# A change to a kernel

A Trainium2 kernel in Tile for eight cores. Each change is traced through the code before it is run; then its result is given, and at the end why.

## The inputs

From the reference program:

~~~python
D_MODEL = 1024
BATCH = 1
SEQ = 256
DEPTH = 2
N_MIXERS = 2
N_HEADS = 16
HEAD_DIM = D_MODEL // N_HEADS
D_ATTN = N_HEADS * HEAD_DIM
DILATED_GROUPS = ((128, 1), (512, 4), (2048, 16))
N_GROUPS = len(DILATED_GROUPS)
BLOCK = 128
D_FF = 7 * D_MODEL // 2
N_EXPERTS = 8
TOP_K = 2
RMS_EPS = 1e-6
kernel_name = 'hybrid_dilated_stickbreaking_moe'
_drawn_inputs = setup_float32
def setup_float32(seed: int = 0) -> dict:
    key = jax.random.key(0)
    ks = jax.random.split(key, 14)
    n_a = (DEPTH + 1) // 2
    n_b = DEPTH // 2
    def w(k, shape, fan_in):
        return jax.random.normal(k, shape, jnp.float32) * (fan_in ** -0.5)
    return {
        'x': jax.random.normal(ks[0], (BATCH, SEQ, D_MODEL), jnp.float32),
        'mix_norm': 1.0 + 0.02 * jax.random.normal(ks[1], (DEPTH, D_MODEL), jnp.float32),
        'ffn_norm': 1.0 + 0.02 * jax.random.normal(ks[2], (DEPTH, D_MODEL), jnp.float32),
        'dil_w_in': w(ks[3], (n_a, D_MODEL, N_GROUPS * 3 * D_ATTN), D_MODEL),
        'dil_w_out': w(ks[4], (n_a, D_ATTN, D_MODEL), D_ATTN),
        'sb_w_qkv': w(ks[5], (n_b, D_MODEL, 3 * D_ATTN), D_MODEL),
        'sb_w_out': w(ks[6], (n_b, D_ATTN, D_MODEL), D_ATTN),
        'ffn_w_gate_up': w(ks[7], (n_a, D_MODEL, 2 * D_FF), D_MODEL),
        'ffn_w_down': w(ks[8], (n_a, D_FF, D_MODEL), D_FF),
        'moe_w_router': w(ks[9], (n_b, D_MODEL, N_EXPERTS), D_MODEL),
        'moe_w_gate_up': w(ks[10], (n_b, N_EXPERTS, D_MODEL, 2 * D_FF), D_MODEL),
        'moe_w_down': w(ks[11], (n_b, N_EXPERTS, D_FF, D_MODEL), D_FF),
        'final_norm': 1.0 + 0.02 * jax.random.normal(ks[12], (D_MODEL,), jnp.float32),
    }
def setup_float32(seed=0):
    import zlib
    import numpy as np
    out = dict(_drawn_inputs(seed))
    spreads = {}
    factors = {}
    for name, (base, spread) in spreads.items():
        noise = np.random.default_rng([zlib.crc32(name.encode()), seed]).standard_normal(out[name].shape)
        drawn = base * np.exp(spread * noise) if base else spread * noise
        out[name] = __import__('jax').numpy.asarray(drawn.astype(out[name].dtype))
    for name, factor in factors.items():
        out[name] = (out[name] * factor).astype(out[name].dtype)
    return out
def setup_inputs():
    return {k: jnp.asarray(v).astype(jnp.bfloat16) for k, v in setup_float32(0).items()}
~~~

## The kernel

This version passes the check below.

~~~python
import numpy as np
import ml_dtypes
from concourse import mybir
import concourse.bass as bass
BF = mybir.dt.bfloat16
F32 = mybir.dt.float32
I32 = mybir.dt.int32
AF = mybir.ActivationFunctionType
OP = mybir.AluOpType
AX = mybir.AxisListType
ALL = [list(range(8))]
NEG = -1e30
EPS = 1e-6
def input_shard_spec():
    m = ("core_a", "core_b", "hbm")
    return {
        "moe_w_gate_up": (None, m, None, None),
        "moe_w_down": (None, m, None, None),
        "dil_w_out": (None, m, None),
        "sb_w_out": (None, m, None),
        "ffn_w_down": (None, m, None),
    }
def _consts():
    bf = ml_dtypes.bfloat16
    i = np.arange(128)
    ident = np.eye(128, dtype=np.float32)
    maskT = np.where(i[:, None] < i[None, :], 0.0, NEG).astype(np.float32)
    ntri = np.where(i[:, None] >= i[None, :], -1.0, 0.0).astype(np.float32)
    none_ = -np.ones((128, 128), np.float32)
    mean = np.full((128, 128), 1.0 / 1024, np.float32)
    ones = np.ones((128, 128), np.float32)
    sut = np.where(i[:, None] < i[None, :], 1.0, 0.0).astype(np.float32)
    cst = np.stack([ident, maskT, ntri, none_, mean, ones, sut], 1).astype(bf)
    sl = 2.0 ** (-8.0 * np.arange(1, 17) / 16)
    mb = np.zeros((8, 128, 2, 2, 3, 128), np.float32)
    for o in range(2):
        rel = o * 128 + i[:, None] - i[None, :]
        for g, dil in enumerate((1, 4, 16)):
            ok = (rel >= 0) & (rel % dil == 0)
            if g == 0:
                ok &= rel <= 128
            for hd in range(16):
                mb[hd // 2, :, hd % 2, o, g] = np.where(ok, -sl[hd] * rel, NEG)
    mb = mb.reshape(8 * 128, 2 * 2 * 384).astype(bf)
    onehot = np.zeros((8, 128, 8), np.float32)
    for e in range(8):
        onehot[e, :, e] = 1
    onehot = onehot.reshape(1024, 8)
    iota = np.broadcast_to(np.arange(256, dtype=np.float32), (128, 256)).copy()
    return cst, mb, onehot, iota
def kernel(tc, ins, outs):
    nc = tc.nc
    out = outs[0]
    V, S, T, G = nc.vector, nc.scalar, nc.tensor, nc.gpsimd
    ET = mybir.EngineType
    cst_np, mb_np, oh_np, iota_np = _consts()
    cst_d = nc.inline_tensor(cst_np)
    mb_d = nc.inline_tensor(mb_np)
    oh_d = nc.inline_tensor(oh_np)
    iota_d = nc.inline_tensor(iota_np)
    pid = nc.sync.partition_id()
    with tc.sbuf_pool(name="w", bufs=1) as W, tc.sbuf_pool(name="s", bufs=1) as P:
        x = ins["x"]
        class Region:
            def __init__(self, m, nm):
                self.t = W.tile([128, 4096], BF, name=f"{nm}{m}", tag=f"wg{m}")
                self.o = 0
            def cut(self, shape, dt=BF):
                n = int(np.prod(shape[1:])) * (2 if dt == F32 else 1)
                ap = self.t[0:shape[0], self.o:self.o + n]
                self.o += n
                assert self.o <= 4096
                if dt == F32:
                    ap = ap.bitcast(F32)
                if len(shape) == 3:
                    ap = ap.rearrange("p (a b) -> p a b", a=shape[1])
                if len(shape) == 4:
                    ap = ap.rearrange("p (a b c) -> p a b c", a=shape[1], b=shape[2])
                return ap
        Z7, Z8, Z9, Z10, Z11, Z12, Z13 = (Region(m, "z") for m in range(7, 14))
        xt = Z13.cut([128, 2, 1024])
        xn = Z13.cut([128, 2, 1024])
        hnT = Z12.cut([128, 8, 256])
        junk = Z12.cut([128, 1024])
        xo = Z12.cut([128, 1024])
        prs = [Z11.cut([128, 3, 384]) for _ in range(2)]
        mb = Z11.cut([128, 2, 2, 384])
        yT = Z11.cut([128, 256])
        pts = [Z10.cut([128, 3, 384]) for _ in range(2)]
        kT = Z10.cut([128, 3, 256])
        dgs = [Z10.cut([128, 2, 128]) for _ in range(2)]
        qA, qB = (Z9.cut([128, 3, 256]) for _ in range(2))
        vA, vB = (Z9.cut([128, 2, 3, 128]) for _ in range(2))
        kS, vS, yT2 = (Z9.cut([128, 256]) for _ in range(3))
        zms = [Z8.cut([128, 384], F32) for _ in range(2)]
        zxs, sps, ats = ([Z8.cut([128, 384]) for _ in range(2)] for _ in range(3))
        hid = Z7.cut([112, 4, 256])
        fsg = [Z7.cut([112, 256], F32) for _ in range(4)]
        idt = P.tile([128, 128], BF, name="idt")
        cst = P.tile([128, 6, 128], BF, name="cst")
        graw = P.tile([128, 128], BF, name="graw")
        oh = P.tile([128, 8], F32, name="oh")
        iota = P.tile([128, 256], F32, name="iota")
        wr16 = P.tile([128, 8, 8], BF, name="wr16")
        slab0 = W.tile([128, 7, 1024], BF, name="slab0", tag="sl0")
        slab1 = W.tile([128, 2, 8, 448], BF, name="slab1", tag="sl1")
        slab2 = W.tile([128, 7, 1024], BF, name="slab2", tag="sl2")
        slab3 = W.tile([128, 7, 1024], BF, name="slab3", tag="sl3")
        def win(g, q):
            c = q * 3 + g
            sl = slab0[:, c, :] if c < 7 else slab2[:, c - 7, :]
            return sl.rearrange("p (k c) -> p k c", k=8)
        wo = slab2[:, 2, :]
        fd = slab2[0:112, 3:7, :]
        fgu = slab1
        def sqkv(q):
            return slab3[:, q, :].rearrange("p (k c) -> p k c", k=8)
        so = slab3[:, 3, :]
        V.memset(xo[:], 0.0)
        V.memset(graw[:], 0.0)
        SYNC = mybir.DependencyInfo(mybir.DependencyClass.Sync, mybir.DependencyReason.DATA)
        def dma(**kw):
            return tc.keep_in_program_order(nc.sync.dma_start(**kw))
        def act_set(name):
            tc.keep_in_program_order(S.preload_act_table_set(name))
        LNEXP, SILU = "natural_log_exp_and_others", "silu_and_others"
        act_set(LNEXP)
        for b in range(2):
            dma(out=xt[:, b, :], in_=x[0, b * 128:(b + 1) * 128, :])
        dma(out=idt[:], in_=cst_d[:, 0, :])
        dma(out=graw[0:16, :], in_=ins["mix_norm"].rearrange("l (f p) -> (l f) p", p=128))
        dma(out=graw[16:32, :], in_=ins["ffn_norm"].rearrange("l (f p) -> (l f) p", p=128))
        dma(out=graw[32:40, :], in_=ins["final_norm"].rearrange("(f p) -> f p", p=128))
        w_in = ins["dil_w_in"]
        def load_win(g, q):
            dma(out=win(g, q), in_=w_in[0, :, bass.ds(pid * 128 + (g * 3072 + q * 1024), 128)].rearrange("(k p) c -> p k c", p=128))
        for g in range(3):
            for q in range(2):
                load_win(g, q)
        dma(out=mb[:], in_=mb_d[bass.ds(pid * 128, 128), :].rearrange("p (h o f) -> p h o f", h=2, o=2))
        for g in range(3):
            load_win(g, 2)
        dma(out=wo, in_=ins["dil_w_out"][0, :, :])
        dma(out=xo[0:32, :], in_=x[0, bass.ds(pid * 32, 32), :])
        dma(out=cst[:], in_=cst_d[:, 1:7, :])
        wgu = ins["ffn_w_gate_up"]
        for kh in range(2):
            for u in range(2):
                dma(out=fgu[:, u, kh * 4:(kh + 1) * 4, :],
                    in_=wgu[0, kh * 512:(kh + 1) * 512, bass.ds(pid * 448 + u * 3584, 448)].rearrange("(k p) c -> p k c", p=128))
        dma(out=fd, in_=ins["ffn_w_down"][0, :, :].rearrange("(j p) f -> p j f", p=112))
        wq, mw, md = ins["sb_w_qkv"], ins["moe_w_gate_up"], ins["moe_w_down"]
        stream = []
        for q in (1, 0, 2):
            stream.append((1.46, lambda q=q: dma(
                out=sqkv(q), in_=wq[0, :, bass.ds(pid * 128 + q * 1024, 128)].rearrange("(k p) c -> p k c", p=128))))
        stream.append((0.8, lambda: dma(out=so, in_=ins["sb_w_out"][0, :, :])))
        stream.append((0.5, lambda: [
            dma(out=oh[:], in_=oh_d[bass.ds(pid * 128, 128), :]),
            dma(out=iota[:], in_=iota_d[:, :]),
            dma(out=wr16[:], in_=ins["moe_w_router"][0, :, :].rearrange("(k p) e -> p k e", p=128))][0]))
        wg = {}
        def ld_wg(m, u, kh):
            if m not in wg:
                wg[m] = W.tile([128, 2, 8, 256], BF, name=f"wg{m}", tag=f"wg{m}")
            return dma(out=wg[m][:, u, kh * 4:(kh + 1) * 4, :],
                       in_=mw[0, 0, kh * 512:(kh + 1) * 512, u * 3584 + m * 256:u * 3584 + (m + 1) * 256].rearrange("(k p) c -> p k c", p=128))
        for m in range(14):
            for u in range(2):
                for kh in range(2):
                    stream.append((0.8, lambda m=m, u=u, kh=kh: ld_wg(m, u, kh)))
        wd = {}
        def ld_wd(m, kq):
            if m not in wd:
                wd[m] = W.tile([128, 28, 256], BF, name=f"wd{m}", tag=f"sl{m}")
            return dma(out=wd[m][:, kq * 7:(kq + 1) * 7, :],
                       in_=md[0, 0, kq * 896:(kq + 1) * 896, m * 256:(m + 1) * 256].rearrange("(k p) c -> p k c", p=128))
        for m in range(4):
            for kq in range(4):
                stream.append((1.4, lambda m=m, kq=kq: ld_wd(m, kq)))
        def pump(us, after=None):
            first = True
            while stream and us > 0:
                t, th = stream.pop(0)
                d = th()
                if first and after is not None:
                    tc.add_manual_dep(d.ins, after.ins.name, SYNC)
                first = False
                us -= t
        maskT, ntri, none_, mean, ones, sut = (cst[:, j, :] for j in range(6))
        ident = idt[:]
        hT = P.tile([128, 8, 32], F32, name="hT")
        gT = P.tile([128, 5, 8], F32, name="gT")
        ev = [P.tile([128, 8, 256], BF, name=f"ev{j}") for j in range(2)]
        rs = P.tile([128, 8, 256], BF, name="rs")
        part = P.tile([128, 8, 256], BF, name="part")
        hn16 = [P.tile([128, 256], BF, name=f"hn16_{j}") for j in range(2)]
        xtok = P.tile([32, 1024], BF, name="xtok")
        xall = ev[0][:].rearrange("p (b r) f -> p b (r f)", b=2)
        gate = P.tile([32, 8], F32, name="gate")
        gall = P.tile([128, 2, 8], F32, name="gall")
        yfin = xtok
        yall = ev[1][:].rearrange("p (b r) f -> p b (r f)", b=2)
        eps = P.tile([128, 1], F32, name="eps")
        G.memset(eps[:], EPS)
        G.memset(qA[64:128], 0.0)
        G.memset(qB[0:64], 0.0)
        G.memset(vA[:, :, :, 64:128], 0.0)
        G.memset(vB[:, :, :, 0:64], 0.0)
        sgs = [P.tile([128, 256], F32, name=f"msg{i}") for i in range(2)]
        for i in range(2):
            G.memset(sgs[i][:], 0.0)
        last = {}
        def rms_rstd(outt, ms):
            n = outt.shape[0]
            tmp = P.tile(list(outt.shape), F32, name="rtmp", tag="rtmp", bufs=2)
            last["ln"] = S.activation(tmp[:], ms, AF.Ln, bias=eps[0:n])
            last["rstd"] = S.activation(outt, tmp[:], AF.Exp, scale=-0.5)
        def add_res(r):
            V.tensor_tensor(out=hT[:].rearrange("p f t -> p (f t)"), in0=hT[:].rearrange("p f t -> p (f t)"), in1=r, op=OP.add)
        def owner_norm(ps_pool, gi, out16):
            sq = P.tile([128, 8, 32], BF, name=f"sq{gi}", tag="sq")
            V.tensor_tensor(out=sq[:], in0=hT[:], in1=hT[:], op=OP.mult)
            hg = P.tile([128, 8, 32], F32, name=f"hg{gi}", tag="hg")
            G.tensor_tensor(out=hg[:], in0=hT[:], in1=gT[:, gi, :].unsqueeze(2).to_broadcast([128, 8, 32]), op=OP.mult)
            ms = ps_pool.tile([128, 512], F32, name=f"ms{gi}", tag="mm")
            for f in range(8):
                T.matmul(ms[:, 0:32], mean, sq[:, f, :], start=(f == 0), stop=(f == 7))
            rstd = P.tile([128, 32], F32, name=f"rstd{gi}", tag="rstd")
            rms_rstd(rstd[:], ms[:, 0:32])
            V.tensor_tensor(out=out16.rearrange("p (f t) -> p f t", f=8), in0=hg[:],
                            in1=rstd[:].unsqueeze(1).to_broadcast([128, 8, 32]), op=OP.mult)
        def evac(i, o, inn):
            return V.tensor_copy(o, inn) if i % 2 == 0 else S.copy(o, inn)
        def put_part(ps_pool, lhs, rhs, nk, part_t):
            evs = []
            for j in range(4):
                ps = ps_pool.tile([128, 512], F32, name="po", tag="mm")
                for ff in range(2):
                    f = 2 * j + ff
                    for k in range(nk):
                        T.matmul(ps[:, ff * 256:(ff + 1) * 256], lhs(k, f), rhs(k), start=(k == 0), stop=(k == nk - 1))
                dst = part_t.rearrange("p s (f t) -> p f s t", f=8)[:, 2 * j:2 * j + 2]
                evs.append(evac(j, dst, ps[:].rearrange("p (f s t) -> p f s t", f=2, s=8)))
            return evs
        ss = P.tile([128, 2], F32, name="ss")
        rs0 = P.tile([128, 2], F32, name="rs0")
        for b in range(2):
            S.activation(junk[:], xt[:, b, :], AF.Square, scale=1.0 / 32, accum_out=ss[:, b:b + 1])
            rms_rstd(rs0[:, b:b + 1], ss[:, b:b + 1])
            V.tensor_scalar(out=xn[:, b, :], in0=xt[:, b, :], scalar1=rs0[:, b:b + 1], scalar2=None, op0=OP.mult)
        with tc.psum_pool(name="pt", bufs=1) as PT:
            gps = PT.tile([128, 128], BF, name="gps")
            T.transpose(gps[:], graw[:], ident)
            V.tensor_copy(gT[:], gps[:, 0:40].rearrange("p (a f) -> p a f", a=5))
            for f in range(8):
                tp = PT.tile([128, 256], BF, name="tp", tag="tp", bufs=4)
                for b in range(2):
                    T.transpose(tp[:, b * 128:(b + 1) * 128], xn[:, b, f * 128:(f + 1) * 128], ident)
                if f % 2 == 0:
                    V.tensor_scalar(out=hnT[:, f, :], in0=tp[:], scalar1=gT[:, 0, f:f + 1], scalar2=None, op0=OP.mult)
                else:
                    S.activation(hnT[:, f, :], tp[:], AF.Copy, scale=gT[:, 0, f:f + 1])
        shared = [rs[:]] + [e[:] for e in ev] + [gall[:]]
        with tc.collective(replica_groups=ALL, shared_outs=shared, sems=9) as cc:
            sems = list(cc.sems)
            def exchange_sum(j, pool):
                inc = cc.remote_dma_broadcast_einops(rs[:], part[:], remote_sem=sems[j], rearrange="R p S f -> S p R f")
                cc.wait_inc(sems[j], inc, acquire=[rs[:]])
                ps = pool.tile([128, 512], F32, name="rsum", tag="mm")
                for r in range(8):
                    T.matmul(ps[:, 0:256], ident, rs[:, r, :], start=(r == 0), stop=(r == 7))
                add_res(ps[:, 0:256])
            def all_gather(j, dst, src, pat, sizes=None):
                inc = cc.remote_dma_broadcast_einops(dst, src, remote_sem=sems[j], repeat=pat, sizes=sizes)
                cc.wait_inc(sems[j], inc, acquire=[dst])
            with tc.psum_pool(name="pa", bufs=1) as PA:
                for g in range(3):
                    for q in range(2):
                        ps = PA.tile([128, 512], F32, name="qk", tag="mm", bufs=2)
                        for k in range(8):
                            T.matmul(ps[:, 0:256], win(g, q)[:, k, :], hnT[:, k, :], start=(k == 0), stop=(k == 7))
                        if q == 0:
                            V.tensor_scalar(out=qA[0:64, g, :], in0=ps[0:64, 0:256], scalar1=0.125, scalar2=None, op0=OP.mult)
                            S.activation(qB[64:128, g, :], ps[64:128, 0:256], AF.Copy, scale=0.125)
                        else:
                            evac(g, kT[:, g, :], ps[:, 0:256])
                sc = []
                for h in range(2):
                    qh = (qA, qB)[h]
                    s_ = PA.tile([128, 3, 512], F32, name="sc", tag="sc", bufs=2)
                    for bank, (o, qb, kb) in enumerate(((0, 0, 0), (1, 1, 0), (0, 1, 1))):
                        T.matmul(s_[:, bank, 0:384], ident, mb[:, h, o, :], start=True, stop=False)
                        for g in range(3):
                            T.matmul(s_[:, bank, g * 128:(g + 1) * 128], qh[:, g, qb * 128:(qb + 1) * 128],
                                     kT[:, g, kb * 128:(kb + 1) * 128], start=False, stop=(g == 2))
                    sc.append(s_)
                for b in range(2):
                    ps = PA.tile([128, 512], F32, name="vps", tag="mm", bufs=2)
                    for g in range(3):
                        for k in range(8):
                            T.matmul(ps[:, g * 128:(g + 1) * 128], hnT[:, k, b * 128:(b + 1) * 128], win(g, 2)[:, k, :],
                                     start=(k == 0), stop=(k == 7))
                    pv = ps[:, 0:384].rearrange("p (g c) -> p g c", g=3)
                    V.tensor_copy(vA[:, b, :, 0:64], pv[:, :, 0:64])
                    S.copy(vB[:, b, :, 64:128], pv[:, :, 64:128])
                for h in range(2):
                    s_ = sc[h]
                    nmx = P.tile([128, 2], F32, name=f"nmx{h}")
                    z = P.tile([128, 2], F32, name=f"z{h}")
                    rz = P.tile([128, 2], F32, name=f"rz{h}")
                    pr, dg = prs[h], dgs[h]
                    for j, bk in enumerate((slice(0, 1), slice(1, 3))):
                        V.tensor_reduce(out=nmx[:, j:j + 1], in_=s_[:, bk, 0:384], axis=AX.XY, op=OP.max, negate=True)
                        S.activation(pr[:, bk, :], s_[:, bk, 0:384], AF.Exp, bias=nmx[:, j:j + 1], accum_out=z[:, j:j + 1])
                        V.reciprocal(rz[:, j:j + 1], z[:, j:j + 1])
                        V.tensor_scalar(out=dg[:, j, :], in0=ident, scalar1=rz[:, j:j + 1], scalar2=None, op0=OP.mult)
                    tp = PA.tile([128, 3, 512], F32, name="ptp", tag="sc", bufs=2)
                    pt = pts[h]
                    for g in range(3):
                        for bank in range(3):
                            T.matmul(tp[:, g, bank * 128:(bank + 1) * 128], pr[:, bank, g * 128:(g + 1) * 128],
                                     dg[:, min(bank, 1), :], start=True, stop=True)
                        evac(g + h, pt[:, g, :], tp[:, g, 0:384])
                yps = PA.tile([128, 512], F32, name="yps", tag="mm", bufs=2)
                for h in range(2):
                    vh = (vA, vB)[h]
                    for g in range(3):
                        T.matmul(yps[:, 0:256], vh[:, 0, g, :], pts[h][:, g, 0:256], start=(h == 0 and g == 0), stop=False)
                        T.matmul(yps[:, 128:256], vh[:, 1, g, :], pts[h][:, g, 256:384], start=False, stop=(h == 1 and g == 2))
                V.tensor_copy(yT[:], yps[:, 0:256])
            with tc.psum_pool(name="pb", bufs=4) as PB:
                e = put_part(PB, lambda k, f: wo[:, f * 128:(f + 1) * 128], lambda k: yT[:], 1, part[:])
                for f in range(8):
                    tp = PB.tile([128, 256], BF, name="tpo", tag="zt", bufs=4)
                    T.transpose(tp[:, 0:128], xo[:, f * 128:(f + 1) * 128], ident)
                    V.tensor_copy(hT[:, f, :], tp[:, 0:32])
                pump(2.5, e[0])
                exchange_sum(0, PB)
                owner_norm(PB, 2, hn16[0][:])
                act_set(SILU)
                pump(7, last["rstd"])
                all_gather(4, ev[0][:], hn16[0][:], "R p f -> S p R f")
                rhs0 = ev[0][:].rearrange("p r (f t) -> p f r t", f=8)
                for j in range(4):
                    gu = PB.tile([112, 2, 256], F32, name="gu", tag="mm")
                    for u in range(2):
                        for k in range(8):
                            T.matmul(gu[:, u, :], fgu[:, u, k, j * 112:(j + 1) * 112], rhs0[:, k], start=(k == 0), stop=(k == 7))
                    sg = fsg[j]
                    S.activation(sg[:], gu[:, 0, :], AF.Silu)
                    V.tensor_tensor(out=hid[:, j, :], in0=sg[:], in1=gu[:, 1, :], op=OP.mult)
                e = put_part(PB, lambda k, f: fd[:, k, f * 128:(f + 1) * 128], lambda k: hid[:, k, :], 4, part[:])
                pump(2.5, e[1])
                act_set(LNEXP)
                exchange_sum(1, PB)
                owner_norm(PB, 1, hn16[1][:])
                pump(7, last["rstd"])
                all_gather(5, ev[1][:], hn16[1][:], "R p f -> S p R f")
                rhs1 = ev[1][:].rearrange("p r (f t) -> p f r t", f=8)
                for q in (1, 0):
                    ps = PB.tile([128, 512], F32, name="qk2", tag="mm")
                    for k in range(8):
                        T.matmul(ps[:, 0:256], sqkv(q)[:, k, :], rhs1[:, k], start=(k == 0), stop=(k == 7))
                    if q == 0:
                        V.tensor_scalar(out=qA[0:64, 0, :], in0=ps[0:64, 0:256], scalar1=0.125, scalar2=None, op0=OP.mult)
                        S.activation(qB[64:128, 0, :], ps[64:128, 0:256], AF.Copy, scale=0.125)
                    else:
                        V.tensor_copy(kS[:], ps[:, 0:256])
                zts, lts = [], []
                for rep in range(2):
                    for h in range(2):
                        qh = (qA, qB)[h][:, 0, :]
                        zt = PB.tile([128, 512], F32, name="zt", tag="zt", bufs=4)
                        T.matmul(zt[:, 0:256], kS[:, 0:128], qh, start=True, stop=False)
                        T.matmul(zt[:, 256:384], kS[:, 128:256], qh[:, 128:256], start=False, stop=False)
                        T.matmul(zt[:, 0:128], ident, maskT, start=False, stop=False)
                        T.matmul(zt[:, 256:384], ident, maskT, start=False, stop=(rep == 0))
                        (zts, lts)[rep].append(zt)
                for h in range(2):
                    zm, zx, sp = zms[h], zxs[h], sps[h]
                    V.tensor_scalar(out=zm[:], in0=zts[h][:, 0:384], scalar1=60.0, scalar2=None, op0=OP.min)
                    V.tensor_scalar(out=zx[:], in0=zts[h][:, 0:384], scalar1=60.0, scalar2=60.0, op0=OP.max, op1=OP.subtract)
                    S.activation(zm[:], zm[:], AF.Exp)
                    S.activation(sp[:], zm[:], AF.Ln, bias=1.0)
                    for w_ in (zx, sp):
                        T.matmul(lts[h][:, 0:256], ntri, w_[:, 0:256], start=False, stop=False)
                        T.matmul(lts[h][:, 128:256], none_, w_[:, 256:384], start=False, stop=False)
                        T.matmul(lts[h][:, 256:384], ntri, w_[:, 256:384], start=False, stop=(w_ is sp))
                ps = PB.tile([128, 512], F32, name="vps2", tag="mm")
                for k in range(8):
                    T.matmul(ps[:, 0:256], sqkv(2)[:, k, :], rhs1[:, k], start=(k == 0), stop=(k == 7))
                V.tensor_copy(vS[:], ps[:, 0:256])
                vtp = PB.tile([128, 2, 128], BF, name="vtp", tag="mm")
                for b in range(2):
                    T.transpose(vtp[:, b, :], vS[:, b * 128:(b + 1) * 128], ident)
                V.tensor_copy(vA[:, :, 0, 0:64], vtp[:, :, 0:64])
                V.tensor_copy(vB[:, :, 0, 64:128], vtp[:, :, 64:128])
                yps = PB.tile([128, 512], F32, name="yps2", tag="mm")
                for h in range(2):
                    at = ats[h]
                    S.activation(at[:], lts[h][:, 0:384], AF.Exp)
                    vh = (vA, vB)[h]
                    T.matmul(yps[:, 0:256], vh[:, 0, 0, :], at[:, 0:256], start=(h == 0), stop=False)
                    T.matmul(yps[:, 128:256], vh[:, 1, 0, :], at[:, 256:384], start=False, stop=(h == 1))
                V.tensor_copy(yT2[:], yps[:, 0:256])
                e = put_part(PB, lambda k, f: so[:, f * 128:(f + 1) * 128], lambda k: yT2[:], 1, part[:])
                pump(2.5, e[0])
                exchange_sum(2, PB)
                wr = P.tile([128, 8, 8], F32, name="wr")
                V.tensor_copy(wr[:], wr16[:])
                sq = P.tile([128, 8, 32], BF, name="sqr", tag="sq")
                V.tensor_tensor(out=sq[:], in0=hT[:], in1=hT[:], op=OP.mult)
                hg = P.tile([128, 8, 32], F32, name="hgr", tag="hg")
                V.tensor_tensor(out=hg[:], in0=hT[:], in1=gT[:, 3, :].unsqueeze(2).to_broadcast([128, 8, 32]), op=OP.mult)
                hg16 = P.tile([128, 8, 32], BF, name="hg16", tag="hg16")
                V.tensor_copy(hg16[:], hg[:])
                ms = PB.tile([128, 512], F32, name="msr", tag="mm")
                for f in range(8):
                    T.matmul(ms[0:32, 0:1], sq[:, f, :], mean[:, 0:1], start=(f == 0), stop=(f == 7))
                lg = PB.tile([128, 512], F32, name="lg", tag="mm")
                for f in range(8):
                    T.matmul(lg[0:32, 0:8], hg[:, f, :], wr[:, f, :], start=(f == 0), stop=(f == 7))
                rstd = P.tile([32, 1], F32, name="rstdr")
                rms_rstd(rstd[:], ms[0:32, 0:1])
                for j in range(2):
                    tp = PB.tile([32, 512], BF, name="xtp", tag="mm")
                    for i in range(4):
                        T.transpose(tp[:, i * 128:(i + 1) * 128], hg16[:, j * 4 + i, :], ident)
                    V.tensor_scalar(out=xtok[:, j * 512:(j + 1) * 512], in0=tp[:], scalar1=rstd[:], scalar2=None, op0=OP.mult)
                all_gather(6, xall[:], xtok[:], "R (b t) f -> S (R t) b f", {"b": 2, "t": 16})
                lgs = P.tile([32, 8], F32, name="lgs")
                V.tensor_scalar(out=lgs[:], in0=lg[0:32, 0:8], scalar1=rstd[:], scalar2=None, op0=OP.mult)
                top = P.tile([32, 8], F32, name="top")
                V.max(out=top[:], in_=lgs[:])
                tw = P.tile([32, 2], F32, name="tw")
                td = P.tile([32, 1], F32, name="td")
                V.tensor_tensor(out=td[:], in0=top[:, 0:1], in1=top[:, 1:2], op=OP.subtract)
                te = P.tile([32, 1], F32, name="te")
                r_ = S.activation(te[:], td[:], AF.Exp, scale=-1.0)
                pump(1000, r_)
                te1 = P.tile([32, 1], F32, name="te1")
                V.tensor_scalar(out=te1[:], in0=te[:], scalar1=1.0, scalar2=None, op0=OP.add)
                tr = P.tile([32, 1], F32, name="tr")
                V.reciprocal(tr[:], te1[:])
                V.tensor_tensor(out=tw[:, 1:2], in0=te[:], in1=tr[:], op=OP.mult)
                V.tensor_tensor(out=tw[:, 0:1], in0=tr[:], in1=tw[:, 1:2], op=OP.subtract)
                g2 = P.tile([32, 8], F32, name="g2")
                V.tensor_scalar(out=g2[:], in0=lgs[:], scalar1=top[:, 1:2], scalar2=tw[:, 1:2], op0=OP.is_ge, op1=OP.mult)
                g1 = P.tile([32, 8], F32, name="g1")
                V.tensor_scalar(out=g1[:], in0=lgs[:], scalar1=top[:, 0:1], scalar2=tw[:, 0:1], op0=OP.is_ge, op1=OP.mult)
                V.tensor_tensor(out=gate[:], in0=g1[:], in1=g2[:], op=OP.add)
                act_set(SILU)
                all_gather(7, gall[:], gate[:], "R (b t) e -> S (R t) b e", {"b": 2, "t": 16})
            with tc.psum_pool(name="pm", bufs=2) as PB:
                gus = [PB.tile([128, 2, 256], F32, name=f"mgu{i}", bufs=1) for i in range(4)]
                for i in range(4):
                    V.memset(gus[i][:, 1, :], 0.0)
                ge8 = P.tile([128, 2, 8], F32, name="ge8")
                V.tensor_tensor(out=ge8[:], in0=gall[:], in1=oh[:].unsqueeze(1).to_broadcast([128, 2, 8]), op=OP.mult)
                ge = P.tile([128, 2], F32, name="ge")
                V.tensor_reduce(out=ge[:], in_=ge8[:], axis=AX.X, op=OP.add)
                sel = P.tile([128, 2], F32, name="sel")
                V.tensor_scalar(out=sel[:], in0=ge[:], scalar1=0.0, scalar2=None, op0=OP.is_gt)
                sel16 = P.tile([128, 2], BF, name="sel16")
                V.tensor_scalar(out=sel16[:], in0=ge[:], scalar1=0.0, scalar2=None, op0=OP.is_gt)
                pps = PB.tile([128, 512], F32, name="pps", tag="mm")
                T.matmul(pps[:, 2:3], ones, sel16[:, 0:1], start=True, stop=False)
                T.matmul(pps[:, 2:3], ones, sel16[:, 1:2], start=False, stop=False)
                T.matmul(pps[:, 0:2], sut, sel16[:], start=False, stop=False)
                T.matmul(pps[:, 1:2], ones, sel16[:, 0:1], start=False, stop=True)
                ci = P.tile([1, 4], I32, name="ci")
                V.tensor_scalar(out=ci[:, 0:1], in0=pps[0:1, 2:3], scalar1=1.0, scalar2=None, op0=OP.max)
                pos = P.tile([128, 2], F32, name="pos")
                V.tensor_copy(pos[:], pps[:, 0:2])
                big = P.tile([1, 1], F32, name="big")
                V.tensor_scalar(out=big[:], in0=pps[0:1, 2:3], scalar1=128.0, scalar2=None, op0=OP.is_gt)
                V.tensor_scalar(out=ci[:, 1:2], in0=big[:], scalar1=255.0, scalar2=1.0, op0=OP.mult, op1=OP.add)
                V.tensor_scalar(out=ci[:, 2:3], in0=big[:], scalar1=127.0, scalar2=1.0, op0=OP.mult, op1=OP.add)
                engs = {ET.PE: T, ET.Activation: S, ET.DVE: V}
                why = "the token count and the two extents derived from it are computed in 1..256"
                nN = nc.values_load(ci[0:1, 0:1], engines=tuple(engs), min_val=1, max_val=256, skip_runtime_bounds_check_because=why)
                rN, rF = {}, {}
                for en, eng in engs.items():
                    rN[en] = eng.shape_register(0)
                    eng.move_shape([rN[en]], [[(1, nN)]])
                def dyn(ap, en, r=None):
                    return ap.shape_from_register((r or rN)[en])
                C = 256
                Sel = P.tile([128, 2, C], BF, name="Sel")
                SelG = P.tile([128, 2, C], BF, name="SelG")
                for b in range(2):
                    V.tensor_scalar(out=Sel[:, b, :], in0=iota[:], scalar1=pos[:, b:b + 1], scalar2=sel[:, b:b + 1], op0=OP.is_equal, op1=OP.mult)
                xe = ev[1]
                for f in range(8):
                    ps = PB.tile([128, 512], F32, name="xps", tag="mm")
                    for b in range(2):
                        T.matmul(dyn(ps[:, 0:C], ET.PE), xall[:, b, f * 128:(f + 1) * 128], dyn(Sel[:, b, :], ET.PE), start=(b == 0), stop=(b == 1))
                    if f % 2 == 0:
                        V.tensor_copy(dyn(xe[:, f, :], ET.DVE), dyn(ps[:, 0:C], ET.DVE))
                    else:
                        S.activation(dyn(xe[:, f, :], ET.Activation), dyn(ps[:, 0:C], ET.Activation), AF.Copy)
                for b in range(2):
                    V.tensor_scalar(out=SelG[:, b, :], in0=iota[:], scalar1=pos[:, b:b + 1], scalar2=ge[:, b:b + 1], op0=OP.is_equal, op1=OP.mult)
                SelT = P.tile([128, 2, 256], BF, name="SelT")
                hd = [ev[0][:, j, :] for j in range(8)]
                for j in range(28):
                    if j == 8:
                        Y2 = Region(2, "y")
                        hd += [Y2.cut([128, 256]) for _ in range(16)]
                        Y3 = Region(3, "y")
                        hd += [Y3.cut([128, 256]) for _ in range(4)]
                        Y0 = Region(0, "y")
                        yT8 = Y0.cut([128, 8, 256])
                        ye = Y0.cut([128, 2, 1024])
                        G.memset(yT8, 0.0)
                        G.memset(ye[:, 1, :], 0.0)
                    if j == 4:
                        for cb in range(2):
                            tp = PB.tile([128, 512], BF, name="stp", tag="zt", bufs=2)
                            for b in range(2):
                                T.transpose(tp[:, b * 128:(b + 1) * 128], SelG[:, b, cb * 128:(cb + 1) * 128], ident)
                            V.tensor_copy(SelT[:, cb, :], tp[:, 0:256])
                        nT = nc.values_load(ci[0:1, 1:2], engines=(ET.PE,), min_val=1, max_val=256, skip_runtime_bounds_check_because=why)
                        nF = nc.values_load(ci[0:1, 2:3], engines=(ET.PE, ET.Activation), min_val=1, max_val=128, skip_runtime_bounds_check_because=why)
                        for en in (ET.PE, ET.Activation):
                            rF[en] = engs[en].shape_register(1)
                            engs[en].move_shape([rF[en]], [[(1, nF)]])
                        rT = T.shape_register(2)
                        T.move_shape([rT], [[(1, nT)]])
                    wt = wg[j // 2]
                    gu = gus[j % 4]
                    for u in range(2):
                        for k in range(8):
                            T.matmul(dyn(gu[:, u, :], ET.PE), wt[:, u, k, (j % 2) * 128:(j % 2 + 1) * 128], dyn(xe[:, k, :], ET.PE), start=(k == 0), stop=(k == 7))
                    sg = sgs[j % 2]
                    S.activation(dyn(sg[:], ET.Activation), dyn(gu[:, 0, :], ET.Activation), AF.Silu)
                    V.tensor_tensor(out=hd[j], in0=sg[:], in1=gu[:, 1, :], op=OP.mult)
                dst_all = part[:].rearrange("p s (f t) -> p f s t", f=8)
                for f in range(8):
                    ps = PB.tile([128, 512], F32, name="yd", tag="mm")
                    for k in range(28):
                        T.matmul(dyn(ps[:, 0:256], ET.PE), wd[f // 2][:, k, (f % 2) * 128:(f % 2 + 1) * 128], dyn(hd[k], ET.PE), start=(k == 0), stop=(k == 27))
                    V.tensor_copy(dyn(yT8[:, f, :], ET.DVE), dyn(ps[:, 0:256], ET.DVE))
                    fs = slice(f * 128, (f + 1) * 128)
                    tp = PB.tile([128, 2, 256], F32, name="ytp", tag="zt", bufs=2)
                    T.matmul(tp[:, 0, 0:128], yT8[:, f, 0:128], ident, start=True, stop=True)
                    S.copy(ye[:, 0, fs], tp[:, 0, 0:128])
                    T.matmul(dyn(tp[:, 1, 0:128], ET.PE, rF), yT8[:, f, 128:256], dyn(ident, ET.PE, rF), start=True, stop=True)
                    S.activation(dyn(ye[:, 1, fs], ET.Activation, rF), dyn(tp[:, 1, 0:128], ET.Activation, rF), AF.Copy)
                    ps = PB.tile([128, 512], F32, name="sc2", tag="zt", bufs=2)
                    T.matmul(ps[:, 0:256], ye[:, 0, fs], SelT[:, 0, :], start=True, stop=False)
                    T.matmul(ps[:, 0:256].shape_from_register(rT), ye[:, 1, fs], SelT[:, 1, :].shape_from_register(rT), start=False, stop=True)
                    evac(f, dst_all[:, f].rearrange("p s (b t) -> p s b t", b=2), ps[:, 0:256].rearrange("p (b s t) -> p s b t", b=2, s=8))
                act_set(LNEXP)
                exchange_sum(3, PB)
                sqf = P.tile([128, 8, 32], BF, name="sqf", tag="sq")
                V.tensor_tensor(out=sqf[:], in0=hT[:], in1=hT[:], op=OP.mult)
                hgf = P.tile([128, 8, 32], BF, name="hgf", tag="hg16")
                V.tensor_tensor(out=hgf[:], in0=hT[:], in1=gT[:, 4, :].unsqueeze(2).to_broadcast([128, 8, 32]), op=OP.mult)
                ms = PB.tile([128, 512], F32, name="msf", tag="mm")
                for f in range(8):
                    T.matmul(ms[0:32, 0:1], sqf[:, f, :], mean[:, 0:1], start=(f == 0), stop=(f == 7))
                rstf = P.tile([32, 1], F32, name="rstf")
                rms_rstd(rstf[:], ms[0:32, 0:1])
                for j in range(2):
                    tp = PB.tile([32, 512], BF, name="ftp", tag="mm")
                    for i in range(4):
                        T.transpose(tp[:, i * 128:(i + 1) * 128], hgf[:, j * 4 + i, :], ident)
                    V.tensor_scalar(out=yfin[:, j * 512:(j + 1) * 512], in0=tp[:], scalar1=rstf[:], scalar2=None, op0=OP.mult)
                all_gather(8, yall[:], yfin[:], "R (b t) f -> S (R t) b f", {"b": 2, "t": 16})
        ov = out[0, :, :].rearrange("(r b t) f -> b r t f", r=8, b=2)
        for b in range(2):
            nc.sync.dma_start(out=ov[b], in_=yall[:, b, :])
~~~

## The check

Each version is built for the chip and then run in the instruction-level simulator with its race detector on. The run must end, and the outputs must be finite and agree with the reference within bounds. A version can fail by a data race, a semaphore race, a deadlock, NaN or inf, wrong values, a read of memory that it has not written, or a refusal by the build. The simulator fills memory that was never written with NaN and refuses most reads of bytes that still belong to an earlier tile. Tile gives a tile its slot at its first write; tiles of one tag take their slots in the order in which the code first writes them, while other ready work may be reordered; a deadlock over slots is found when the kernel is built.

## Change 1, to the kernel above

~~~diff
--- before.py
+++ after.py
@@ -78,24 +78,24 @@
                     ap = ap.rearrange("p (a b c) -> p a b c", a=shape[1], b=shape[2])
                 return ap
         Z7, Z8, Z9, Z10, Z11, Z12, Z13 = (Region(m, "z") for m in range(7, 14))
-        xt = Z13.cut([128, 2, 1024])
-        xn = Z13.cut([128, 2, 1024])
-        hnT = Z12.cut([128, 8, 256])
-        junk = Z12.cut([128, 1024])
-        xo = Z12.cut([128, 1024])
-        prs = [Z11.cut([128, 3, 384]) for _ in range(2)]
-        mb = Z11.cut([128, 2, 2, 384])
-        yT = Z11.cut([128, 256])
+        xt = Z7.cut([128, 2, 1024])
+        xn = Z7.cut([128, 2, 1024])
+        hnT = Z8.cut([128, 8, 256])
+        junk = Z8.cut([128, 1024])
+        xo = Z8.cut([128, 1024])
+        prs = [Z9.cut([128, 3, 384]) for _ in range(2)]
+        mb = Z9.cut([128, 2, 2, 384])
+        yT = Z9.cut([128, 256])
         pts = [Z10.cut([128, 3, 384]) for _ in range(2)]
         kT = Z10.cut([128, 3, 256])
         dgs = [Z10.cut([128, 2, 128]) for _ in range(2)]
-        qA, qB = (Z9.cut([128, 3, 256]) for _ in range(2))
-        vA, vB = (Z9.cut([128, 2, 3, 128]) for _ in range(2))
-        kS, vS, yT2 = (Z9.cut([128, 256]) for _ in range(3))
-        zms = [Z8.cut([128, 384], F32) for _ in range(2)]
-        zxs, sps, ats = ([Z8.cut([128, 384]) for _ in range(2)] for _ in range(3))
-        hid = Z7.cut([112, 4, 256])
-        fsg = [Z7.cut([112, 256], F32) for _ in range(4)]
+        qA, qB = (Z13.cut([128, 3, 256]) for _ in range(2))
+        vA, vB = (Z13.cut([128, 2, 3, 128]) for _ in range(2))
+        kS, vS, yT2 = (Z13.cut([128, 256]) for _ in range(3))
+        zms = [Z12.cut([128, 384], F32) for _ in range(2)]
+        zxs, sps, ats = ([Z12.cut([128, 384]) for _ in range(2)] for _ in range(3))
+        hid = Z11.cut([112, 4, 256])
+        fsg = [Z11.cut([112, 256], F32) for _ in range(4)]
         idt = P.tile([128, 128], BF, name="idt")
         cst = P.tile([128, 6, 128], BF, name="cst")
         graw = P.tile([128, 128], BF, name="graw")
@@ -335,11 +335,11 @@
                     tp = PB.tile([128, 256], BF, name="tpo", tag="zt", bufs=4)
                     T.transpose(tp[:, 0:128], xo[:, f * 128:(f + 1) * 128], ident)
                     V.tensor_copy(hT[:, f, :], tp[:, 0:32])
-                pump(2.5, e[0])
+                pump(4.4, e[3])
                 exchange_sum(0, PB)
                 owner_norm(PB, 2, hn16[0][:])
                 act_set(SILU)
-                pump(7, last["rstd"])
+                pump(15, last["rstd"])
                 all_gather(4, ev[0][:], hn16[0][:], "R p f -> S p R f")
                 rhs0 = ev[0][:].rearrange("p r (f t) -> p f r t", f=8)
                 for j in range(4):
@@ -351,11 +351,11 @@
                     S.activation(sg[:], gu[:, 0, :], AF.Silu)
                     V.tensor_tensor(out=hid[:, j, :], in0=sg[:], in1=gu[:, 1, :], op=OP.mult)
                 e = put_part(PB, lambda k, f: fd[:, k, f * 128:(f + 1) * 128], lambda k: hid[:, k, :], 4, part[:])
-                pump(2.5, e[1])
+                pump(4.4, e[3])
                 act_set(LNEXP)
                 exchange_sum(1, PB)
                 owner_norm(PB, 1, hn16[1][:])
-                pump(7, last["rstd"])
+                pump(10.5, last["rstd"])
                 all_gather(5, ev[1][:], hn16[1][:], "R p f -> S p R f")
                 rhs1 = ev[1][:].rearrange("p r (f t) -> p f r t", f=8)
                 for q in (1, 0):
@@ -405,7 +405,7 @@
                     T.matmul(yps[:, 128:256], vh[:, 1, 0, :], at[:, 256:384], start=False, stop=(h == 1))
                 V.tensor_copy(yT2[:], yps[:, 0:256])
                 e = put_part(PB, lambda k, f: so[:, f * 128:(f + 1) * 128], lambda k: yT2[:], 1, part[:])
-                pump(2.5, e[0])
+                pump(5.0, e[3])
                 exchange_sum(2, PB)
                 wr = P.tile([128, 8, 8], F32, name="wr")
                 V.tensor_copy(wr[:], wr16[:])
@@ -438,7 +438,7 @@
                 V.tensor_tensor(out=td[:], in0=top[:, 0:1], in1=top[:, 1:2], op=OP.subtract)
                 te = P.tile([32, 1], F32, name="te")
                 r_ = S.activation(te[:], td[:], AF.Exp, scale=-1.0)
-                pump(1000, r_)
+                pump(0.8, r_)
                 te1 = P.tile([32, 1], F32, name="te1")
                 V.tensor_scalar(out=te1[:], in0=te[:], scalar1=1.0, scalar2=None, op0=OP.add)
                 tr = P.tile([32, 1], F32, name="tr")
@@ -449,7 +449,7 @@
                 V.tensor_scalar(out=g2[:], in0=lgs[:], scalar1=top[:, 1:2], scalar2=tw[:, 1:2], op0=OP.is_ge, op1=OP.mult)
                 g1 = P.tile([32, 8], F32, name="g1")
                 V.tensor_scalar(out=g1[:], in0=lgs[:], scalar1=top[:, 0:1], scalar2=tw[:, 0:1], op0=OP.is_ge, op1=OP.mult)
-                V.tensor_tensor(out=gate[:], in0=g1[:], in1=g2[:], op=OP.add)
+                pump(1000, V.tensor_tensor(out=gate[:], in0=g1[:], in1=g2[:], op=OP.add))
                 act_set(SILU)
                 all_gather(7, gall[:], gate[:], "R (b t) e -> S (R t) b e", {"b": 2, "t": 16})
             with tc.psum_pool(name="pm", bufs=2) as PB:
~~~

### Trace

1. The hunks, in the diff's order.
- Region hunk: `xt`, `xn` move from Z13 to Z7; `hnT`, `junk`, `xo` from Z12 to Z8; `prs`, `mb`, `yT` from Z11 to Z9; `qA/qB`, `vA/vB`, `kS/vS/yT2` from Z9 to Z13; `zms`, `zxs/sps/ats` from Z8 to Z12; `hid`, `fsg` from Z7 to Z11. Z10 keeps its contents. Tags wg7 to wg13 are touched.
- First exchange: `pump(2.5, e[0])` becomes `pump(4.4, e[3])`; `pump(7, ...)` becomes `pump(15, ...)`.
- Second exchange: `pump(4.4, e[3])` and `pump(10.5, ...)`.
- Third exchange: `pump(5.0, e[3])`.
- Router: `pump(1000, r_)` becomes `pump(0.8, r_)`, and `pump(1000, ...)` now wraps the `gate` add.

2. Do the new cuts fit `assert self.o <= 4096`, in 2-byte elements?
- Z7: 2048 + 2048 = 4096.
- Z8: 2048 + 1024 + 1024 = 4096.
- Z9: 2·1152 + 1536 + 256 = 4096.
- Z10: 2304 + 768 + 512 = 3584.
- Z11: 1024 + 4·512 = 3072.
- Z12: 2·768 + 6·384 = 3840.
- Z13: 2·768 + 2·768 + 3·256 = 3840.

Equality passes the assert. Each fp32 cut starts at an even element (`zms` at 0 and 768, `fsg` from 1024), so at a multiple of 4 bytes. The Trainium skill's SBUF page asks that an operand start at a multiple of its element size, and these do. No tile is added, and the tag sizes are unchanged.

3. Which loads does each pump emit now? The list holds three `sqkv` at 1.46, `so` at 0.8, the triple at 0.5, 56 `ld_wg` at 0.8 and 16 `ld_wd` at 1.4. The loop runs while `us > 0`.
- Pump 1, 4.4: 2.94, 1.48, 0.02, which is still above 0, then `so`. Four entries.
- Pump 2, 15: the triple leaves 14.5; 14.5/0.8 = 18.1, so 19 gate/up loads: wg0 to wg3 whole and three quarters of wg4.
- Pump 3, 4.4: six loads, 25 in all: the end of wg4, wg5, one of wg6.
- Pump 4, 10.5: fourteen loads, 39 in all: three of wg6, wg7, wg8, three of wg9.
- Pump 5, 5.0: seven loads, 46 in all: the last of wg9, wg10, two of wg11.
- Pump 6, 0.8: one load, 47.
- Pump 7: the last of wg11, wg12, wg13, and all wd0 to wd3.

The stream empties, so every `wg[m]` and `wd[m]` key exists before the expert loop reads it.

4. Is any wg load emitted while its region still has a later user in the code? That would park the ordered sync queue on a slot whose release comes later. wg0 to wg6 have no earlier tile under their tags, so pumps 2 and 3 wait for no slot, nor does the first part of pump 4, which still finishes wg6.

wg7 at pump 4 takes Z7. `xt` is last read by the `V.tensor_scalar` writing `xn`, and `xn` by the `tp` transposes in pool `pt`. Both are long before, and their input DMAs are the first on the queue.

wg8 at pump 4 takes Z8. `hnT` ends with the `vps` matmuls. `xo` ends with `T.transpose(tp[:, 0:128], xo[...], ident)`, which stands before pump 1. Its own load is in the opening DMA group.

wg9 at pump 4 takes Z9. `prs` ends with the `ptp` matmuls, `mb` with the `sc` matmuls, and `yT` with the first `put_part`. All three precede `exchange_sum(0, PB)`.

5. The later ones. wg10 at pump 5 takes Z10: `pts` ends at `yps`, `kT` at `sc`, `dgs` at `ptp`. wg11 at pump 5 takes Z11: `fsg` is last read when `hid` is written, and `hid` by the second `put_part`. These come before `exchange_sum(1, PB)`, while pump 5 follows the third `put_part`.

wg12 at pump 7 takes Z12: `zms`, `zxs` and `sps` end at the `lts` matmuls, `ats` at `yps2`. wg13 takes Z13: `qA`/`qB` end at the `zt` matmuls, `vA`/`vB` at `yps2`, and `yT2` at the third `put_part`. Nothing touches Z12 or Z13 after that. The mapping puts regions that die sooner under tags that load sooner.

6. First-write order per tag: could a wg tile be first written before its z tile? Z11 is first written at `S.activation(sg[:], ...)` in the FFN, ahead of pump 5 in the code. Z12 is first written by `V.tensor_scalar(out=zm[:], ...)`, ahead of pump 7. Z13 starts with `G.memset(qA[64:128], 0.0)`. Code order is z then wg for all seven tags.

7. The slabs. wd0 takes `sl0` after `win`; wd1 `sl1` after `fgu`; wd2 `sl2` after `wo` and `fd`; wd3 `sl3` after `sqkv` and `so`. All are read before pump 7, whose place moves only later. `Region(2)`, `Region(3)` and `Region(0)` are first written at j = 8 or after, when wg0, wg2 and wg3 (last read at j = 1, 5 and 7) have had their last readers.

8. Do the manual edges close a cycle? `tc.add_manual_dep(d.ins, after.ins.name, SYNC)` ties the first load of each pump to `after`. `e[3]` is the `S.copy` of the last `part` slice; it needs `wo`, `fd` or `so`. At pump 5 `so` came in pump 1, and `fd` is in the opening group. `last["rstd"]` needs the preceding exchange, which needs no stream load.

The `gate` add needs `lgs`, hence `wr16`, loaded in pump 2. The pump 6 load waits on `te`, from the same chain. No `after` depends on a load behind it. `V.tensor_tensor` must return an object with `.ins`; the same wrapper family supplies `.ins` from `V.tensor_copy` in `e[0]` of the code before the change. The body of the builder is not printed.

9. Is data read before its load? `sqkv(1)`, `sqkv(0)`, `sqkv(2)` and `so` are emitted in pump 1, ahead of their readers. `oh`, `iota` and `wr16` are emitted in pump 2, ahead of the router. Tile therefore sees each write before its read in the trace. Zeroed halves follow their names: the four `G.memset` lines use `qA`, `qB`, `vA`, `vB`, now in Z13, and the attention writes fill the other halves.

10. Could heavier traffic unbalance the exchanges? Ordering between cores is by data: a peer sends exchange j+1 into `rs` only after the gather between, which this core sends only after `add_res` of exchange j. Gather 6 into `ev[0]` follows exchange 2, after every `rhs0` read. Speed of the weight loads enters none of these. PSUM tags, banks and `start` flags are untouched, and the partition starts of every operand are as they were, so no DVE quadrant pair is new.

11. Weighing. The riskiest new access is the early load of wg7 to wg9 at pump 4 and of wg11 at pump 5, over regions that held activations. `T.transpose(tp[:, 0:128], xo[...])`, the first `put_part` reading `yT`, and the second `put_part` reading `hid` close it, since all stand earlier in the code and need nothing behind those loads on the sync queue. Sizes are exact, and no fault was met. The remaining doubt is unseen builder behaviour with more loads in flight around the collectives. The forecast is a pass.

Verdict before the run: it passes the check (chance of passing: 92 in 100).

### Result

The version passed the check.

## Why change 1 passed

A near version deadlocked:

~~~text
concourse.bass_interp.DeadlockException: Deadlock detected!
Tile y0_1191 (needed by I-1192, InstMemset from kernel.py::516) is waiting for a slot of tag 'wg0' of pool 'w' (bufs=1); all of that tag's slots are held by wg0_515.
Tile wg9_709 (needed by I-710, InstDMACopy from kernel.py::123) is waiting for a slot of tag 'wg9' (without tag= or offset=, a tile's tag is its name) of pool 'w' (bufs=1); all of that tag's slots are held by z9_108.
Tile z8_107 (needed by I-756, InstTensorScalarPtr from kernel.py::382) is waiting for a slot of tag 'wg8' of pool 'w' (bufs=1); all of that tag's slots are held by wg8_704.
[cut]
~~~

From that version to this one:

~~~diff
--- before.py
+++ after.py
@@ -79,22 +79,22 @@
                 return ap
         Z7, Z8, Z9, Z10, Z11, Z12, Z13 = (Region(m, "z") for m in range(7, 14))
-        xt = Z13.cut([128, 2, 1024])
-        xn = Z13.cut([128, 2, 1024])
-        hnT = Z12.cut([128, 8, 256])
-        junk = Z12.cut([128, 1024])
-        xo = Z12.cut([128, 1024])
-        prs = [Z11.cut([128, 3, 384]) for _ in range(2)]
-        mb = Z11.cut([128, 2, 2, 384])
-        yT = Z11.cut([128, 256])
+        xt = Z7.cut([128, 2, 1024])
+        xn = Z7.cut([128, 2, 1024])
+        hnT = Z8.cut([128, 8, 256])
+        junk = Z8.cut([128, 1024])
+        xo = Z8.cut([128, 1024])
+        prs = [Z9.cut([128, 3, 384]) for _ in range(2)]
+        mb = Z9.cut([128, 2, 2, 384])
+        yT = Z9.cut([128, 256])
         pts = [Z10.cut([128, 3, 384]) for _ in range(2)]
         kT = Z10.cut([128, 3, 256])
         dgs = [Z10.cut([128, 2, 128]) for _ in range(2)]
-        qA, qB = (Z9.cut([128, 3, 256]) for _ in range(2))
-        vA, vB = (Z9.cut([128, 2, 3, 128]) for _ in range(2))
-        kS, vS, yT2 = (Z9.cut([128, 256]) for _ in range(3))
-        zms = [Z8.cut([128, 384], F32) for _ in range(2)]
-        zxs, sps, ats = ([Z8.cut([128, 384]) for _ in range(2)] for _ in range(3))
-        hid = Z7.cut([112, 4, 256])
-        fsg = [Z7.cut([112, 256], F32) for _ in range(4)]
+        qA, qB = (Z13.cut([128, 3, 256]) for _ in range(2))
+        vA, vB = (Z13.cut([128, 2, 3, 128]) for _ in range(2))
+        kS, vS, yT2 = (Z13.cut([128, 256]) for _ in range(3))
+        zms = [Z12.cut([128, 384], F32) for _ in range(2)]
+        zxs, sps, ats = ([Z12.cut([128, 384]) for _ in range(2)] for _ in range(3))
+        hid = Z11.cut([112, 4, 256])
+        fsg = [Z11.cut([112, 256], F32) for _ in range(4)]
         idt = P.tile([128, 128], BF, name="idt")
         cst = P.tile([128, 6, 128], BF, name="cst")
~~~

The easiest break is a weight tile taking a region's slot before the activation tile of that tag has been first written. Tile gives slots at first write, in code order within a tag, and here `W` has `bufs=1`.

The enlarged pumps emit 39 gate/up loads by `pump(10.5, last["rstd"])`: all of wg7 and wg8, three of wg9. In the near version, same pumps, `zms` sits in Z8 and is first written later, by `V.tensor_scalar(out=zm[:], ...)`. The message shows that: z8_107 waits for wg8_704. wg8 is freed only after its expert matmuls, which need the attention that z8 holds up. wg9_709 waits for z9_108, because Z9 there holds `qA`/`qB`, `vA`/`vB` and `yT2`, in use until the third `put_part`. y0_1191 waits for wg0_515, downstream.

The change closes this with `zms = [Z12.cut(...)]` and `qA, qB = (Z13.cut(...)...)`: wg12 and wg13 load only at `pump(1000, V.tensor_tensor(out=gate[:], ...))`. Z7, Z8 and Z9 now hold tiles last read before `exchange_sum(0, PB)`.

The kernel before the change had the old mapping, protected by small pumps: 23 gate/up loads, into wg5, before `pump(1000, r_)`, which follows the attention.

On a chip. No chip run of this version is shown, and a pass in the simulator leaves that open.

The trace in hindsight. Steps 4 to 6 decided it: first-write order and last readers per tag; step 3's counts (19, 25, 39, 46, 47) recount correctly.

- Step 5, "`zms`, `zxs` and `sps` end at the `lts` matmuls": `zms` ends earlier, at `S.activation(sp[:], zm[:], AF.Ln, bias=1.0)`.
- Step 5, "regions that die sooner under tags that load sooner": Z10's last read is `yps`, before Z9's `yT` is even written.
- Step 1, "Tags wg7 to wg13 are touched": the region hunk leaves Z10, and so tag wg10, as it was.

All three leave the verdict intact. The `.ins` of the `gate` add in step 8 rested on unprinted code; the pass settles it, along with the slot question.

To carry over. When prefetch loads move earlier into single-slot tags shared with activations, count which tile each pump reaches. Then check for each tag that whichever tile is first written earlier, activation or weight, needs nothing behind the other's first write, up to its own last reader.
